# A change to a kernel

A Trainium2 kernel in raw Bass. Each change is traced through the code before it is run; then its result is given, and at the end why.

## The inputs

From the reference program:

~~~python
D_MODEL = 1024
BATCH = 1
SEQ = 256
DEPTH = 2
GRID_W = 64
CTX_LEN = 256
N_MIXERS = 3
Q_BLOCK = 128
ROPE_THETA = 10000.0
NORM_EPS = 1e-6
N_MOD = 6
MLA_HEADS = 8
MLA_Q_LORA = 512
MLA_KV_LORA = 256
MLA_NOPE = 128
MLA_ROPE = 64
MLA_V = 128
CONV_WIDTH = 3
CONV_DIM = D_MODEL
GQA_HEADS = 16
GQA_KV_HEADS = 8
GQA_HEAD_DIM = 128
MOE_GROUPS = 4
MOE_EXPERTS_PER_GROUP = 8
MOE_EXPERTS = MOE_GROUPS * MOE_EXPERTS_PER_GROUP
MOE_TOP_K = 2
MOE_FF = 512
MOE_BLOCK = 128
N_A_LAYERS = DEPTH // 2
N_B_LAYERS = DEPTH - N_A_LAYERS
RMS_EPS = 1e-6
GATED_NORM_EPS = 1e-5
SSM_EXPAND = 2
SSM_D_INNER = SSM_EXPAND * D_MODEL
SSM_HEAD_DIM = 64
SSM_N_HEADS = SSM_D_INNER // SSM_HEAD_DIM
SSM_N_GROUPS = 8
SSM_D_STATE = 128
SSM_CONV = 4
SSM_CHUNK = 128
SSM_CONV_DIM = SSM_D_INNER + 2 * SSM_N_GROUPS * SSM_D_STATE
SSM_IN_DIM = SSM_D_INNER + SSM_CONV_DIM + SSM_N_HEADS
ATT_PATTERNS = ((128, 1), (512, 4), (2048, 16))
ATT_N_GROUPS = len(ATT_PATTERNS)
ATT_HEAD_DIM = 128
def setup_inputs(seed=0):
    out = dict(first_inputs(seed))
    for name, value in second_inputs(seed + 1).items():
        if name != "x":
            out[name + "_2"] = value
    return out
def setup_inputs(seed=0):
    import zlib
    import numpy as np
    out = dict(_drawn_inputs(seed))
    spreads = {}
    factors = {'mla_g_q': 8.0,
     'mla_g_kv': 5.9,
     'a_norm_2': 3.796,
     'ssm_conv_b_2': 4.102,
     'ssm_d_2': 53.328,
     'ssm_norm_2': 5.718,
     'kv_norm_2': 8.0,
     'b_norm_2': 8.0,
     'ffn_norm_2': 5.367}
    for name, (base, spread) in spreads.items():
        noise = np.random.default_rng([zlib.crc32(name.encode()), seed]).standard_normal(out[name].shape)
        drawn = base * np.exp(spread * noise) if base else spread * noise
        out[name] = __import__('jax').numpy.asarray(drawn.astype(out[name].dtype))
    for name, factor in factors.items():
        out[name] = (out[name] * factor).astype(out[name].dtype)
    return out
~~~

## The kernel

This version passes the check below. Parts that the changes do not touch are left out, as marked.

~~~python
import itertools
from contextlib import ExitStack
import numpy as np
import concourse.bass as bass
from concourse import mybir
from concourse.alu_op_type import AluOpType as ALU
F32 = mybir.dt.float32
F32R = mybir.dt.float32r
I32 = mybir.dt.int32
U32 = mybir.dt.uint32
ACT = mybir.ActivationFunctionType
AX = mybir.AxisListType
P = 128
BANK = 512
SLOT = 4096
RING = 6
HALF = SLOT // 2
D = 1024
KD = D // P
SEQ = 256
# ... lines 21 to 24 left out
MLA_NOPE = 128
MLA_ROPE = 64
# ... lines 27 to 37 left out
D_INNER = 2048
HEAD_P = 64
HEADS = D_INNER // HEAD_P
SSM_G = 8
STATE = 128
HG = HEADS // SSM_G
# ... lines 44 to 50 left out
ATT_D = 128
ROPE_DIM = ATT_D // 4
# ... lines 53 to 65 left out
    at, out = 0, {}
# ... lines 67 to 73 left out
    at, out = 0, {}
# ... lines 75 to 84 left out
    def up(self, *key):
        self.n += self.step
        if key:
            self.mark(*key)
        return self.sem, self.step
    def mark(self, *key):
        assert self.known or key not in self.values, key
        assert not self.known or self.values[key] == self.n, key
        self.values[key] = self.n
    def at(self, *key):
        return self.sem, self.values[key] if self.known else 1
# ... lines 96 to 101 left out
        self.engine, self.passed = engine, {}
    def wait_ge(self, sem, value):
        if value > self.passed.get(sem, 0):
            self.passed[sem] = value
            self.engine.wait_ge(sem, value)
# ... lines 107 to 117 left out
        self.tensor, self.size, self.at, self.rounded = tensor, size, 0, rounded
    def take_twins(self, *shape):
        at = self.at
        plain = self.take(*shape)
        self.at = at
# ... lines 123 to 125 left out
    def take(self, *shape, tensor=None):
        n = int(np.prod(shape))
        view = shaped((tensor or self.tensor)[:, self.at:self.at + n], shape)
        self.at += n
        assert self.at <= self.size, (self.at, self.size)
        return view
# ... lines 132 to 138 left out
def across(ap, n, dim=1):
    shape = list(ap.shape)
    return ap.unsqueeze(dim).broadcast_to([*shape[:dim], n, *shape[dim:]])
# ... lines 142 to 146 left out
        self.turn, self.held, self.emptied = 0, set(), [self.first] * len(self.psum)
    def next(self, signal, *key):
        while self.turn in self.held:
            self.turn = (self.turn + 1) % len(self.psum)
        b, self.turn = self.turn, (self.turn + 1) % len(self.psum)
        (before, name), self.emptied[b], self.table[key] = self.emptied[b], (signal, key), b
        return self.psum[b], before.at(*name)
# ... lines 154 to 157 left out
    def of(self, *key):
        return self.psum[self.table[key]]
# ... lines 160 to 162 left out
        self.slots, self.rounded = zip(*[k.twins(f"ring_{i}", [P, SLOT]) for i in range(RING)])
        self.landed = [k.counted(f"ring_landed_{i}", 16) for i in range(RING)]
# ... lines 165 to 167 left out
        self.number, self.half, self.freed = 0, 0, [(self.k.constants, ("constants",))] * RING
        self.halves = {}
# ... lines 170 to 172 left out
        self.halves = {}
    def half_of(self, area):
        return self.slots[area // 2][:, (area % 2) * HALF:(area % 2 + 1) * HALF]
class Chunk:
    def __init__(self, k, name, *pieces, split=True):
        self.k, self.ring, self.name, self.pieces, self.split = k, k.ring, name, pieces, split
        self.size = max(first + int(np.prod(shape)) for shape, first, *_ in pieces)
        self.number = 0
    def fetch(self, e, w):
        ring = self.ring
        self.number = ring.number
        slot = self.number % RING
        signal, key = ring.freed[slot]
        w.wait_ge(*signal.at(*key))
# ... lines 187 to 189 left out
        for shape, first, source, *part in self.pieces:
            view = shaped(ring.slots[slot][:, first:first + int(np.prod(shape))], shape)
            e.dma_start(part[0](view) if part else view, source).then_inc(*ring.landed[slot].up())
        ring.landed[slot].mark(self.name)
    def landed(self):
        return self.ring.landed[self.number % RING].at(self.name)
# ... lines 196 to 200 left out
    def high(self):
        return self.cut(self.ring.rounded, 1)
    def low(self):
        return self.cut(self.ring.rounded)
    def round_scalar(self, e, w):
        ring, n = self.ring, self.size
        w.wait_ge(*self.landed())
        signal, key = self.before
        w.wait_ge(*signal.at(*key))
        e.activation(ring.rounded[(self.number + 1) % RING][:, 0:n].bitcast(F32R), ring.slots[self.number % RING][:, 0:n],
                     ACT.Copy).then_inc(*self.k.act.up("high", self.name))
    def rest_vector(self, e, w):
        ring, slot, n = self.ring, self.number % RING, self.size
        w.wait_ge(*self.k.act.at("high", self.name))
# ... lines 215 to 220 stand in the diff
    def __init__(self, k, name, n_k, source):
        self.k, self.ring, self.name, self.n_k, self.source, self.number = k, k.ring, name, n_k, source, 0
        self.first = name[-1] * n_k
    def view(self):
        return self.ring.half_of(self.area).rearrange("p (k n) -> p k n", k=self.n_k)
    def fetch(self, e, w):
        ring = self.ring
        self.number, ring.half = ring.half, ring.half + 1
        self.area = self.number % (2 * RING)
        signal, key = ring.halves.get(self.area, ring.freed[self.area // 2])
        ring.halves[self.area] = (self.k.pe, ("half free", self.number))
        w.wait_ge(*signal.at(*key))
        e.dma_start(self.view(), self.source).then_inc(*ring.half_landed[self.area].up(self.name))
    def landed(self):
        return self.ring.half_landed[self.area].at(self.name)
class Modulation:
    def __init__(self, k, layer, first, steps, row):
        self.k, self.layer, self.first, self.end, self.row = k, layer, first, first + steps, row
# ... lines 239 to 243 left out
    def step_tensor(self, e, w, at, turn=True):
        k, chunk = self.k, self.chunks[at]
        bank, emptied = k.banks.next(k.act, "mod row", self.layer, at)
        w.wait_ge(*emptied)
        w.wait_ge(*chunk.landed())
# ... lines 249 to 256 left out
    def turn_tensor(self, e, w, at):
        k = self.k
        bank, emptied = k.banks.next(k.dve, "mod part", self.layer, at)
# ... lines 260 to 263 left out
        end.then_inc(*k.pe.up("mod turn", self.layer, at))
    def close_tensor(self, e, w):
        self.turn_tensor(e, w, self.end - 1)
    def step_scalar(self, e, w, at):
        k = self.k
        w.wait_ge(*k.pe.at("mod row", self.layer, at))
        if at - 2 >= self.first:
            w.wait_ge(*k.pe.at("mod turn", self.layer, at - 2))
        bank = k.banks.of("mod row", self.layer, at)
        e.activation(self.row(at), bank[:, :], ACT.Copy).then_inc(*k.act.up("mod row", self.layer, at))
    def step_vector(self, e, w, at):
        k, dve = self.k, self.k.dve
        parts = k.banks.of("mod part", self.layer, at)[:, :].rearrange("p (t j c) -> p t c j", t=4, j=4)[:, :, 0:2, :]
        w.wait_ge(*k.pe.at("mod turn", self.layer, at))
        e.tensor_reduce(k.mod[:, self.layer, 4 * at:4 * at + 4, :], parts, AX.X, ALU.add
                        ).then_inc(*dve.up("mod part", self.layer, at))
    def close_vector(self, e, w):
# ... lines 281 to 286 left out
        for which, (j, norm) in enumerate(((1, "norm_mix"), (4, "norm_ffn"))):
            if tiles.start <= j * KD and (j + 1) * KD <= tiles.stop:
                w.wait_ge(*dve.now())
                e.scalar_tensor_tensor(k.gain[:, self.layer, which, :, :], mod[:, j * KD:(j + 1) * KD, :], 1.0,
                                       along(k.col(norm)[:, self.layer, :], 2), ALU.add, ALU.mult
                                       ).then_inc(*dve.up("gain", self.layer, which))
class Squares:
    def __init__(self, k, name, T, buffers, per=1):
        self.k, self.name, self.T, self.buffers, self.per = k, name, T, buffers, per
    def square_scalar(self, e, w, n, value, ready):
        k = self.k
        w.wait_ge(*ready)
        if n >= 2:
            w.wait_ge(*k.pe.at("sum", self.name, n - 2))
        e.activation(self.buffers[n % 2], value, ACT.Square).then_inc(*k.act.up("square", self.name, n))
    def open_tensor(self, e, w):
        k = self.k
        _, emptied = k.banks.next(k.dve, "mean", self.name)
        k.banks.hold("mean", self.name)
        w.wait_ge(*emptied)
    def tile_tensor(self, e, w, n, final):
        k, buf = self.k, self.buffers[n % 2]
        w.wait_ge(*k.act.at("square", self.name, n))
# ... lines 310 to 314 left out
    def tokens_tensor(self, e, w, n, cols, final):
        k, buf = self.k, self.buffers[n % 2]
        w.wait_ge(*k.act.at("square", self.name, n))
# ... lines 318 to 325 left out
class Kernel:
# ... lines 327 to 333 left out
        self.banks = Banks(self.psum, (self.constants, ("constants",)))
        self.ring = Ring(self)
        self.layout, ncol = column_layout()
        self.row_at, nrow = row_layout()
        self.cols, self.rows = self.sb("cols", [P, ncol]), self.sb("rows", [P, nrow])
        self.mats = self.sb("mats", [P, len(MATS), P])
        self.X = self.sb("residual", [P, KD, SEQ + CTX])
# ... lines 341 to 343 left out
        self.gain = self.sb("gain", [P, 2, 2, KD, 2])
# ... lines 345 to 353 left out
        at = -(-self.nc.sbuf_base // 32) * 32
# ... lines 355 to 358 left out
    def col(self, name):
        at, shape = self.layout[name]
        return shaped(self.cols[:, at:at + int(np.prod(shape))], shape)
    def row(self, name):
        at, n = self.row_at[name]
# ... lines 364 to 380 left out
    def turn(self, e, out, in_, rows=P):
        return e.transpose(out, in_, self.mats[0:rows, 0, 0:rows])
    def product3(self, e, w, out, weights, values, n_k, ready, tiles=None, weights_move=False, start=True, stop=True):
        ends = []
        for n, (a, b) in enumerate(((0, 0), (0, 1), (1, 0))):
            w.wait_ge(*ready[a])
            for k in range(n_k):
                if tiles:
                    w.wait_ge(*tiles(b, k))
                lhs, rhs = (values[b](k), weights[a](k)) if weights_move else (weights[a](k), values[b](k))
                end = e.matmul(out, lhs.bitcast(F32R), rhs.bitcast(F32R), start=start and n == 0 and k == 0,
                               stop=stop and n == 2 and k == n_k - 1)
            ends.append(end)
        return ends
    def linear3_tensor(self, e, w, chunk, tag, first, n, values, n_k, T, empties, tiles=None, after=None):
        pe, (high,), (low,) = self.pe, chunk.high(), chunk.low()
        for t in range(n):
            bank, emptied = self.banks.next(empties(first + t), tag, first + t)
            w.wait_ge(*emptied)
            cols = slice(t * P, (t + 1) * P)
            ends = self.product3(e, w, bank[:, 0:T], (lambda k: high[:, k, cols], lambda k: low[:, k, cols]), values, n_k,
                                 chunk.ready(), tiles)
            if t == n - 1:
                ends[1].then_inc(*pe.up("free", chunk.number + 1))
# ... lines 405 to 409 left out
        bank, emptied = self.banks.next(self.dve, "mean", name)
# ... lines 411 to 433 left out
            e.tensor_tensor(low(k).bitcast(F32R), value(k), high(k), ALU.subtract).then_inc(*self.dve.up(tag, "low", k))
# ... lines 435 to 445 left out
    def modulated_parts_vector(self, e, w, tag, layer, T, high, low):
        halves = [(c, slice(c * SEQ, (c + 1) * SEQ)) for c in range(T // SEQ)]
# ... lines 448 to 460 left out
    def modulated_parts_scalar(self, e, w, tag, layer, T, high):
        for k in range(KD):
            for c in range(T // SEQ):
                cols = slice(c * SEQ, (c + 1) * SEQ)
# ... lines 465 to 468 left out
    def gated_vector(self, e, w, tag, m, T, layer, j):
        out = self.banks.of(tag, m)
        w.wait_ge(*self.pe.at(tag, m))
        for c in range(T // SEQ):
            cols = slice(c * SEQ, (c + 1) * SEQ)
# ... lines 474 to 507 left out
class Mla:
    def __init__(self, k):
        self.k, a, T = k, k.a, SEQ + CTX
        self.T, self.tables = T, k.counted("tables_landed", 16)
        ar = k.arena()
        self.CQ = ar.take(4, SEQ)
        ar.at = 0
        self.S = [ar.take(BANK) for _ in range(2)]
# ... lines 516 to 526 left out
        self.x_parts = (lambda i: x_high[:, i, :]), (lambda i: k.A_rounded[:, i, :])
# ... lines 528 to 542 left out
        for c in range(2):
            pieces, heads = [], slice(4 * c, 4 * c + 4)
# ... lines 545 to 556 left out
        for at in range(3):
# ... lines 558 to 567 left out
        for at in range(7, 12):
# ... lines 569 to 571 left out
    def tensor(self, e, w):
        k, T = self.k, self.T
        pe, act, dve, banks = k.pe, k.act, k.dve, k.banks
        k.mean_tensor(e, w, "mla in", k.A, KD, T, D)
        for at in range(4):
# ... lines 577 to 579 left out
        high, low = self.w_dkv.high(), self.w_dkv.low()
        for m in range(3):
            which, cols = (0, slice(m * P, (m + 1) * P)) if m < 2 else (1, slice(0, P))
            bank, emptied = banks.next(dve if m < 2 else act, "ckv", m)
            w.wait_ge(*emptied)
            ends = k.product3(e, w, bank[:, :], [lambda i, v=v: v[which][:, i, cols] for v in (high, low)], self.x_parts, KD,
# ... lines 586 to 679 left out
    def scalar(self, e, w):
        k, T = self.k, self.T
        pe, act, dve, banks = k.pe, k.act, k.dve, k.banks
        for at, n, view in ((0, SEQ, self.cos), (SEQ, SEQ, self.sin), (2 * SEQ, P, self.rot)):
# ... lines 684 to 688 left out
        for at in range(3):
# ... lines 690 to 709 left out
        scale = float(MLA_NOPE + MLA_ROPE) ** -0.5
# ... lines 711 to 753 left out
        k, T = self.k, self.T
        pe, act, dve, pool, banks = k.pe, k.act, k.dve, k.pool, k.banks
        k.mean_vector(e, w, "mla in", T, NORM_EPS)
        k.root_vector(e, w, "mla in", T)
        for at in range(3):
# ... lines 759 to 772 left out
        for buf, n_k, n, name, gain in ((self.CQ, 4, SEQ, "cq", "g_q"), (self.CKV, 2, T, "ckv", "g_kv")):
# ... lines 774 to 850 left out
class Moe:
    def __init__(self, k, layer, T, cap, before):
        self.k, self.layer, self.T, self.cap, self.before, a = k, layer, T, cap, before, k.a
# ... lines 854 to 860 left out
        ar = k.arena()
        self.table = ar.take(EXPERTS, 2, NT)
        self.column = ar.take(2, NT)
        self.slots, self.zero = ar.take(P), ar.take(P)
# ... lines 865 to 881 left out
        self.both, self.tmp = ar.take(NT, EXPERTS), ar.take(NT, EXPERTS)
# ... lines 883 to 890 left out
        self.gate, self.up = (a[n][layer].rearrange("x (h p j) n -> x p h j n", h=2, p=P) for n in ("moe_w_gate", "moe_w_up"))
# ... lines 892 to 898 left out
        self.key = ("moe", layer)
# ... lines 900 to 912 left out
        for name, cols in (("moe_w_group", slice(0, GROUPS)), ("moe_w_expert", slice(GROUPS, GROUPS + EXPERTS))):
# ... lines 914 to 940 left out
    def gate_up_tensor(self, e, bank, x, n, gate, up):
        cap, ends = self.cap, [None, None]
# ... lines 943 to 966 left out
        k, layer, T, NT, key = self.k, self.layer, self.T, self.NT, self.key
        pe, act, dve, pool, banks = k.pe, k.act, k.dve, k.pool, k.banks
# ... lines 969 to 975 left out
        bank, emptied = banks.next(dve, key, "logits")
# ... lines 977 to 998 left out
        bank, emptied = banks.next(dve, key, "ranks")
# ... lines 1000 to 1081 left out
        k, layer, T, NT, cap, key = self.k, self.layer, self.T, self.NT, self.cap, self.key
        pe, act, dve, banks = k.pe, k.act, k.dve, k.banks
# ... lines 1084 to 1141 left out
        k, layer, T, NT, cap, key = self.k, self.layer, self.T, self.NT, self.cap, self.key
        pe, act, dve, banks = k.pe, k.act, k.dve, k.banks
# ... lines 1144 to 1219 left out
        bank = banks.of(key, "ranks")
# ... lines 1221 to 1284 left out
        k, at = self.k, self.k.X[:, m, 0:self.T]
# ... lines 1286 to 1302 left out
    def more_views(self):
        slots = self.k.ring.slots
# ... lines 1305 to 1317 left out
                                    ).then_inc(self.more["landed"].sem, 16)
                    e.dma_start(self.more_views()[2].rearrange("p (k n) -> p k n", k=KF),
                                self.down[bass.ds(x, 1)].rearrange("x p k n -> p (x k) n")
                                ).then_inc(self.more["landed"].sem, 16)
# ... lines 1322 to 1326 left out
        gate, up, down = (view.rearrange("p (k n) -> p k n", k=n) for view, n in zip(self.more_views(), (KD, KD, KF)))
# ... lines 1328 to 1424 left out
class Conv:
    def __init__(self, k, before):
        self.k, self.before, a = k, before, k.a
        ar = k.arena()
# ... lines 1429 to 1432 left out
        self.w_out = [k.weights(("conv out", n), a["conv_w_out"][0], KD, n * 512, 512) for n in range(2)]
        self.x_parts = k.parts_of_A()
# ... lines 1435 to 1444 left out
        k, T = self.k, SEQ
        act, dve, banks = k.act, k.dve, k.banks
        k.meet(w, self.before)
        for chunk, (part, first) in zip(self.w_in, self.tiles):
# ... lines 1449 to 1460 left out
    def scalar(self, e, w):
        k, T = self.k, SEQ
        pe, act, dve, banks, taps = k.pe, k.act, k.dve, k.banks, k.col("conv_w")
# ... lines 1464 to 1466 left out
        def halve(m):
            w.wait_ge(*dve.at(("conv", 0), m))
            e.activation(self.Z_high[:, m, :].bitcast(F32R), self.Z[:, m, :], ACT.Copy).then_inc(*act.up("z high", m))
        for n, (part, first) in enumerate(self.tiles):
            (self.w_in + self.w_out)[n + 1].round_scalar(e, w)
            for m in range(first, first + 4):
                if part == 1:
                    w.wait_ge(*pe.at(("conv", 1), m))
                    e.activation(self.C[:, m, :], banks.of(("conv", 1), m)[:, 0:T], ACT.Copy).then_inc(*act.up(("conv", 1), m))
# ... lines 1476 to 1488 left out
    def vector(self, e, w):
        k, T = self.k, SEQ
        pe, act, dve, pool, banks, taps = k.pe, k.act, k.dve, k.pool, k.banks, k.col("conv_w")
# ... lines 1492 to 1494 left out
        def halve(m):
            w.wait_ge(*act.at("z high", m))
            e.tensor_tensor(self.Z_low[:, m, :].bitcast(F32R), self.Z[:, m, :], self.Z_high[:, m, :], ALU.subtract
                            ).then_inc(*dve.up("z low", m))
        w.wait_ge(*pool.at("conv pads"))
        for n, (part, first) in enumerate(self.tiles):
# ... lines 1501 to 1532 left out
class Between:
# ... lines 1534 to 1552 left out
    def vector(self, e, w):
        k, gain = self.k, self.k.col("final_1")
# ... lines 1555 to 1564 left out
class Ssm:
    def __init__(self, k, before):
# ... lines 1567 to 1571 left out
        self.pad = SSM_CONV - 1
        self.PB, self.acc = ar.take(4, SEQ + self.pad), ar.take(4, SEQ)
        self.dt, self.acs, self.eacs, self.adt = (ar.take(NC, HEADS) for _ in range(4))
        self.t1, self.t2, self.tail = ar.take(NC, HEADS), ar.take(NC, HEADS), ar.take(HEADS)
# ... lines 1576 to 1585 stand in the diff
        self.w_xbc = [k.weights(("ssm xbc", n), w_in, KD, D_INNER + n * 512, 512) for n in range(8)]
        dt_cols = w_in.rearrange("(k p) n -> p k n", p=P)[:, :, D_INNER + 4096:D_INNER + 4096 + HEADS]
        self.w_dt = Chunk(k, "ssm dt", ((KD, HEADS), 0, dt_cols))
        self.w_out = [k.weights(("ssm out", n), a["ssm_w_out_2"][0], 16, n * 256, 256) for n in range(4)]
        self.squares = Squares(k, "ssm out", SEQ, [k.rstd[:, 0:SEQ], k.rstd[:, SEQ:]])
    def prepare_scalar(self, e, w):
        self.w_xbc[0].round_scalar(e, w)
    def prepare_vector(self, e, w):
        self.w_xbc[0].rest_vector(e, w)
    def by_tokens(self, c):
        return [lambda i, x=x: x(i)[:, c * P:(c + 1) * P] for x in self.x_parts]
# ... lines 1597 to 1600 left out
    def by_head(self, view):
        return view.rearrange("p m (h d) -> p m h d", d=HEAD_P)
    def along_heads(self, row, grp):
        return along(row[:, grp * HG:(grp + 1) * HG].rearrange("p (m h) -> p m h", m=2), HEAD_P)
# ... lines 1605 to 1625 stand in the diff
        w.wait_ge(*emptied)
        w.wait_ge(*k.dve.at("ssm adt"))
        n = self.NC * HEADS
        e.matmul(bank[:, 0:n], k.mat("upto"), self.adt.rearrange("p c h -> p (c h)"), start=True, stop=True)
        e.matmul(bank[:, P:P + HEADS], k.mat("ones"), self.adt[:, 0, :], start=True, stop=True).then_inc(*k.pe.up("ssm sums"))
# ... lines 1631 to 1648 left out
    def scores_tensor(self, e, w, s):
        k = self.k
        grp, c = divmod(s, self.NC)
        cols = slice(c * P, (c + 1) * P)
# ... lines 1653 to 1660 left out
        e.matmul(bank[:, :], k.mat("ones"), self.R[s % 2], start=True, stop=True).then_inc(*k.pe.up("decay", s))
    def z_tensor(self, e, w, s):
# ... lines 1663 to 1670 left out
        for i in range(12 * half, 12 * half + 12):
            (a, b), j = ((0, 0), (0, 1), (1, 0))[i // KD], i % KD
            w.wait_ge(*chunk.ready()[a])
            end = e.matmul(bank[:, :], values[b](j).bitcast(F32R), parts[a][:, j, :].bitcast(F32R), start=i == 0,
                           stop=i == 3 * KD - 1)
            if c == self.NC - 1 and i == 2 * KD - 1:
                end.then_inc(*pe.up("free", chunk.number + 1))
        if half:
            end.then_inc(*pe.up("ssm z", n, c))
            if c == self.NC - 1:
                pe.mark("free", chunk.number)
# ... lines 1682 to 1684 left out
    def sums_of_step_tensor(self, e, w, s):
        k, pe, banks = self.k, self.k.pe, self.k.banks
        grp, c = divmod(s, self.NC)
        bank, emptied = banks.next(k.dve, "diag", s)
        w.wait_ge(*emptied)
        w.wait_ge(*k.pool.at("xc", s))
# ... lines 1691 to 1697 stand in the diff
            bank, emptied = banks.next(k.act, "state", grp)
            w.wait_ge(*emptied)
            w.wait_ge(*k.act.at("bt", grp // 4))
            w.wait_ge(*k.pool.at("xd", grp))
            e.matmul(bank[:, 0:256], self.BT[:, grp * STATE:(grp + 1) * STATE], self.XD, start=True, stop=True
# ... lines 1703 to 1721 left out
    def first_out_tensor(self, e, w, tiles, final):
        k, pe, chunk = self.k, self.k.pe, self.w_out[0]
        parts, values = (chunk.high()[0], chunk.low()[0]), self.y_parts()
        for m in range(2):
# ... lines 1726 to 1730 left out
            ends = []
            for n, (a, b) in enumerate(((0, 0), (0, 1), (1, 0))):
                w.wait_ge(*chunk.ready()[a])
# ... lines 1734 to 1738 left out
            if final:
                if m == 1:
                    ends[1].then_inc(*pe.up("free", chunk.number + 1))
                ends[2].then_inc(*pe.up("ssm out", m))
                k.banks.drop("ssm out", m)
        if final:
            pe.mark("free", chunk.number)
    def tensor(self, e, w):
        k, T = self.k, SEQ
        pe, act, dve = k.pe, k.act, k.dve
        k.meet(w, self.before)
        for n, chunk in enumerate(self.w_xbc):
            k.linear3_tensor(e, w, chunk, "ssm xbc", 4 * n, 4, self.x_parts, KD, T, lambda m: act,
# ... lines 1752 to 1757 stand in the diff
                self.xs_tensor(e, w, n - 1)
        self.bt_tensor(e, w)
        self.scores_tensor(e, w, 0)
# ... lines 1761 to 1783 left out
    def scalar(self, e, w):
# ... lines 1785 to 1793 left out
        def xs(q, c):
            w.wait_ge(*pe.at("xs", q, c))
            e.activation(self.of_pair(q, c), banks.of("xs", q, c)[:, :].rearrange("p (m d) -> p m d", m=4), ACT.Copy
                         ).then_inc(*act.up("xs", q, c))
        w.wait_ge(*pool.at("ssm pads"))
        for m in range(32):
            if m % 4 == 0:
                for chunk in self.next_chunks(m // 4):
# ... lines 1802 to 1812 stand in the diff
                w.wait_ge(*dve.at("ssm sums"))
                e.activation(self.tail, self.tail, ACT.Exp).then_inc(*act.up("tail"))
                e.activation(self.eacs, self.acs, ACT.Exp).then_inc(*act.up("eacs"))
            if m >= 4:
# ... lines 1817 to 1819 left out
            e.activation(self.PB[:, m % 4, self.pad:], banks.of("ssm xbc", m)[:, 0:T], ACT.Copy
                         ).then_inc(*act.up("ssm xbc", m))
            w.wait_ge(*act.now())
            e.activation(self.acc[:, m % 4, :], self.PB[:, m % 4, 0:T], ACT.Copy, scale=taps[:, m, 0:1]
# ... lines 1824 to 1828 left out
        for q in range(2):
            w.wait_ge(*pe.at("bt", q))
            e.activation(self.BT[:, q * 512:(q + 1) * 512], banks.of("bt", q)[:, :], ACT.Copy).then_inc(*act.up("bt", q))
        def scores(s):
# ... lines 1833 to 1835 left out
            e.activation(self.CB[s % 2], banks.of("cb", s)[:, 0:P], ACT.Copy).then_inc(*act.up("cb", s))
            w.wait_ge(*dve.at("decay", s))
            e.activation(self.E[s % 2], self.E[s % 2], ACT.Exp).then_inc(*act.up("decay", s))
# ... lines 1839 to 1843 left out
        def square(n):
            for c in range(NC):
                w.wait_ge(*(pool if n < 3 else dve).at("gated", n, c))
                for j in range(2):
                    if n or c:
# ... lines 1849 to 1854 stand in the diff
            e.activation(ss, ss, ACT.Sqrt).then_inc(*act.up("ssm root", n))
        scores(0)
        for s in range(self.steps):
            if s + 1 < self.steps:
                scores(s + 1)
# ... lines 1860 to 1868 stand in the diff
                    w.wait_ge(*pe.at("off", grp - 1))
                e.activation(self.PREV, banks.of("state", grp)[:, 0:256], ACT.Copy).then_inc(*act.up("state", grp))
# ... lines 1871 to 1876 stand in the diff
            for m in (2 * n - 2, 2 * n - 1):
                if m >= 0:
                    self.squares.square_scalar(e, w, m, k.X[:, m, 0:T], dve.at("ssm out", m))
        self.then.prepare_scalar(e, w)
        for m in (6, 7):
            self.squares.square_scalar(e, w, m, k.X[:, m, 0:T], dve.at("ssm out", m))
# ... lines 1883 to 1891 left out
    def scale(self, e, w, engine, n):
# ... lines 1893 to 1897 left out
    def vector(self, e, w):
        k, NC, T = self.k, self.NC, SEQ
        pe, act, dve, pool, banks = k.pe, k.act, k.dve, k.pool, k.banks
        dt, t1, t2, adt, acs = self.dt, self.t1, self.t2, self.adt, self.acs
# ... lines 1902 to 1932 left out
        def cumulated():
            bank = banks.of("ssm sums")
            w.wait_ge(*pe.at("ssm sums"))
            e.tensor_copy(acs.rearrange("p c h -> p (c h)"), bank[:, 0:NC * HEADS]).then_inc(*dve.up())
            tt(self.tail, bank[:, P:P + HEADS], acs[:, 0, :], ALU.subtract, "ssm sums")
        taps = k.col("ssm_conv_w")
        for m in range(32):
            if m % 4 == 0:
                for chunk in self.next_chunks(m // 4):
                    chunk.rest_vector(e, w)
            buf = self.acc[:, m % 4, :]
            w.wait_ge(*act.at("ssm tap", m))
            for j in range(1, SSM_CONV):
                if j > 1:
                    w.wait_ge(*dve.now())
# ... lines 1948 to 1958 stand in the diff
        def decay(s):
            grp, c = divmod(s, NC)
            if s >= 2:
                w.wait_ge(*pe.at("diag", s - 2))
            w.wait_ge(*pe.at("decay", s))
# ... lines 1964 to 1978 stand in the diff
            w.wait_ge(*pool.at("skip", s))
            w.wait_ge(*pe.at("diag", s))
            e.tensor_tensor(y, banks.of("diag", s)[:, 0:256].rearrange("p (m d) -> p m d", m=2), y, ALU.add
                            ).then_inc(*dve.up("diag", s))
            if c:
# ... lines 1984 to 1986 left out
                for h in range(HG):
                    head, y1 = grp * HG + h, y[:, h // 2, h % 2 * HEAD_P:(h % 2 + 1) * HEAD_P]
                    end = e.scalar_tensor_tensor(y1, banks.of("off", grp)[:, h * HEAD_P:(h + 1) * HEAD_P],
# ... lines 1990 to 1992 left out
        def mean(n):
            ss = self.ss[:, :, 2 * n:2 * n + 2]
            w.wait_ge(*act.at("ssm square", n, NC - 1, 1))
            e.tensor_scalar(ss, ss, 1.0 / 256.0, GATED_EPS, ALU.mult, ALU.add).then_inc(*dve.up("ssm mean", n))
        def invert(n):
            ss = self.ss[:, :, 2 * n:2 * n + 2]
            w.wait_ge(*act.at("ssm root", n))
            e.reciprocal(ss, ss).then_inc(*dve.up("ssm norm", n))
        gain = k.col("ssm_norm")
        highs, lows = self.y_parts()
        def part(n):
            for q in (2 * n, 2 * n + 1):
# ... lines 2005 to 2014 stand in the diff
                dve.mark("ssm y", q)
        decay(0)
        weigh(0)
        for s in range(self.steps):
            if s + 1 < self.steps:
                decay(s + 1)
# ... lines 2021 to 2028 stand in the diff
        self.gate(e, w, dve, 3)
        mean(3)
        invert(3)
        w.wait_ge(*dve.now())
        self.scale(e, w, dve, 3)
        part(3)
        for n in range(4):
            if n < 3:
                self.w_out[n + 1].rest_vector(e, w)
# ... lines 2038 to 2044 left out
    def gpsimd(self, e, w):
# ... lines 2046 to 2050 left out
        def ramp(s):
            grp, c = divmod(s, NC)
            if s >= 2:
                w.wait_ge(*pe.at("decay", s - 2))
# ... lines 2055 to 2057 left out
        def values(s):
# ... lines 2059 to 2064 left out
            if c == 0:
# ... lines 2066 to 2069 left out
                e.tensor_tensor(self.by_head(self.XD), xc, self.along_heads(self.tail, grp), ALU.mult).then_inc(*pool.up("xd", grp))
            e.tensor_tensor(x, x, self.along_heads(k.row("d_skip"), grp), ALU.mult).then_inc(*pool.up("skip", s))
        def masked(s):
            w.wait_ge(*act.at("cb", s))
            if s >= 2:
                w.wait_ge(*dve.at("weighted", s - 2))
            e.tensor_tensor(self.CB_masked[s % 2], self.CB[s % 2], upto, ALU.mult).then_inc(*pool.up("masked", s))
# ... lines 2077 to 2094 left out
class Ffn:
# ... lines 2096 to 2117 left out
    def tensor(self, e, w):
# ... lines 2119 to 2121 left out
        for n, chunk in enumerate(self.w_up):
            parts = chunk.high(), chunk.low()
            for t in range(2):
                bank, emptied = banks.next(act, key, "up", 2 * n + t)
                w.wait_ge(*emptied)
                for j in range(2):
                    weights = [lambda i, v=v: v[j][:, i, t * P:(t + 1) * P] for v in parts]
                    ends = k.product3(e, w, bank[:, j * T:(j + 1) * T], weights, self.x_parts, KD, chunk.ready(),
                                      k.norm_tiles(key))
                if t == 1:
                    ends[1].then_inc(*pe.up("free", chunk.number + 1))
                ends[2].then_inc(*pe.up(key, "up", 2 * n + t))
# ... lines 2134 to 2139 left out
        for n, (chunk, (first, n_k)) in enumerate(zip(self.w_down, self.down)):
            (high,), (low,), final = chunk.high(), chunk.low(), n + 1 == len(self.down)
            for m in range(KD):
# ... lines 2143 to 2145 left out
                ends = k.product3(e, w, outs[m][:, 0:T], weights, values, n_k, chunk.ready(), h_ready, start=n == 0, stop=final)
                if m == KD - 1:
                    ends[1].then_inc(*pe.up("free", chunk.number + 1))
                    ends[2].then_inc(*pe.up("free", chunk.number))
                    if final:
                        pe.mark(key, "out", m)
                elif final:
                    ends[2].then_inc(*pe.up(key, "out", m))
# ... lines 2154 to 2159 left out
    def scalar(self, e, w):
# ... lines 2161 to 2164 left out
        def make_h(m):
# ... lines 2166 to 2169 left out
            e.activation(self.H_high[:, m, :].bitcast(F32R), self.H[:, m, :], ACT.Copy).then_inc(*act.up(key, "h high", m))
# ... lines 2171 to 2238 left out
class Dilated:
    def __init__(self, k, before):
# ... lines 2241 to 2251 left out
        plain, rounded = (x.rearrange("p k t -> p (k t)") for x in (k.A, k.A_rounded))
# ... lines 2253 to 2265 left out
        scale = float(ATT_D) ** -0.5
# ... lines 2267 to 2286 left out
    def tensor(self, e, w):
# ... lines 2288 to 2298 left out
        def heads(n, last):
# ... lines 2300 to 2303 left out
            for j in range(2):
                cols = slice((t + j) * P, (t + j + 1) * P)
                ends = k.product3(e, w, bank[:, j * T:(j + 1) * T], (lambda i: high[:, i, cols], lambda i: low[:, i, cols]),
# ... lines 2307 to 2314 left out
        def tokens(chunk, cols, dst_at):
            (high,), (low,), n = chunk.high(), chunk.low(), cols.stop - cols.start
            for c in range(2):
                bank, emptied = banks.next(act, "att v", dst_at, c)
                w.wait_ge(*emptied)
                ends = k.product3(e, w, bank[:, 0:n], (lambda i: high[:, i, cols], lambda i: low[:, i, cols]),
                                  [lambda i, x=x: x(i)[:, c * P:(c + 1) * P] for x in self.k_parts], KD, chunk.ready(),
                                  weights_move=True)
# ... lines 2323 to 2439 left out
    def vector(self, e, w):
        k, T, R = self.k, SEQ, ROPE_DIM
# ... lines 2442 to 2466 left out
        def softmax(h, q):
# ... lines 2468 to 2470 left out
            for first, count in self.score_banks(q):
                lo, size = first * n, count * n
# ... lines 2473 to 2482 left out
        def values(h, q):
            out, cols = banks.of("att o", h, q)[:, 0:P], slice(q * P, (q + 1) * P)
# ... lines 2485 to 2507 left out
class Finish:
# ... lines 2509 to 2520 left out
    def vector(self, e, w):
        k, gain = self.k, self.k.col("final_2")
# ... lines 2523 to 2613 left out
def _vectors(v):
# ... lines 2615 to 2625 left out
    cols = np.concatenate([parts[n].reshape(P, -1) for n in column_layout()[0]], axis=1)
# ... lines 2627 to 2651 left out
~~~

## The check

Each version is built for the chip and then run in the instruction-level simulator with its race detector on. The run must end, and the outputs must be finite and agree with the reference within bounds. A version can fail by a data race, a semaphore race, a deadlock, NaN or inf, wrong values, a read of memory that it has not written, or a refusal by the build. The simulator fills memory that was never written with NaN and refuses most reads of bytes that still belong to an earlier tile. The race detector takes semaphore waits and drains, with what follows from them, as order. Queue order serves between TensorE's matmuls and transposes, except in the row-tile case below; on another engine it does not order a compute instruction's write after an earlier compute instruction's read, whatever the distance. It also counts as data races, when nothing orders them, two engines on one PSUM bank and 32-partition quadrant, reads included; two matmuls from different row tiles of one tiling mode into one bank and quadrant; and two Pool instructions in which different Q7 cores both read or both write the same 16 partitions, the cores being counted from each operand's start partition. A wait on an engine's compute instruction covers its earlier compute instructions. Most reads of SBUF or PSUM bytes last written under another tensor's name are refused, padding included.

## Change 1, to the kernel above

~~~diff
--- before.py
+++ after.py
@@ -215,6 +215,23 @@
         e.tensor_tensor(ring.rounded[slot][:, 0:n].bitcast(F32R), ring.slots[slot][:, 0:n],
                         ring.rounded[(self.number + 1) % RING][:, 0:n], ALU.subtract
                         ).then_inc(*self.k.dve.up("low", self.name))
+    def round_piece_scalar(self, e, w, q):
+        ring, cols = self.ring, slice(q * self.size // 4, (q + 1) * self.size // 4)
+        w.wait_ge(*self.landed())
+        signal, key = self.before
+        w.wait_ge(*signal.at(*key))
+        e.activation(ring.rounded[(self.number + 1) % RING][:, cols].bitcast(F32R), ring.slots[self.number % RING][:, cols],
+                     ACT.Copy).then_inc(*self.k.act.up("high", self.name, q))
+        if q == 3:
+            self.k.act.mark("high", self.name)
+    def rest_piece_vector(self, e, w, q):
+        ring, slot, cols = self.ring, self.number % RING, slice(q * self.size // 4, (q + 1) * self.size // 4)
+        w.wait_ge(*self.k.act.at("high", self.name, q))
+        e.tensor_tensor(ring.rounded[slot][:, cols].bitcast(F32R), ring.slots[slot][:, cols],
+                        ring.rounded[(self.number + 1) % RING][:, cols], ALU.subtract
+                        ).then_inc(*self.k.dve.up("low", self.name, q))
+        if q == 3:
+            self.k.dve.mark("low", self.name)
     def ready(self):
         return self.k.act.at("high", self.name), self.k.dve.at("low", self.name)
 class Half:
@@ -1576,10 +1593,12 @@
         self.neg_a, self.ss = ar.take(HEADS), ar.take(NC, SSM_G)
         self.BT = self.PB.rearrange("p a b -> p (a b)")[:, 0:SSM_G * STATE]
         idle = lambda n: k.X[:, 2 * n:2 * n + 2, SEQ:]
-        self.R, self.E = [idle(0), idle(1)], [idle(2), idle(3)]
-        self.CB, self.CB_masked = [ar.take(P), ar.take(P)], [ar.take(P), ar.take(P)]
-        self.XC, self.XD = [ar.take(2, P), ar.take(2, P)], ar.take(2, P)
+        halves = lambda m: k.X[:, m, SEQ:].rearrange("p (a t) -> p a t", a=2)
+        self.R, self.E = [idle(0), idle(1)], [ar.take(HG, P), ar.take(HG, P)]
+        self.CB, self.CB_masked = ([halves(m)[:, n, :] for n in range(2)] for m in (4, 5))
+        self.XC, self.XD = [halves(6), halves(7)], ar.take(2, P)
         self.PREV, self.squared = ar.take(2 * P), [ar.take(2, P), ar.take(2, P)]
+        self.by_heads = ar.take(SEQ)
         self.x_parts = k.parts_of_A()
         w_in = a["ssm_w_in_2"][0]
         self.w_z = [k.weights(("ssm z", n), w_in, KD, n * 512, 512) for n in range(4)]
@@ -1605,21 +1624,28 @@
     def y_parts(self):
         return (lambda i: self.XBC_rounded[:, i, :]), (lambda i: self.Z_low[:, :, i * P:(i + 1) * P])
     def y_ready(self, part, i):
-        return self.k.dve.at("ssm y low" if part else "ssm y high", i)
+        return self.k.dve.at("ssm y low", i) if part else self.k.act.at("ssm y high", i)
     def sync(self, e, w):
         for chunk in self.w_xbc[:1] + [self.w_dt] + self.w_xbc[1:] + self.w_z + self.w_out:
             chunk.fetch(e, w)
     def dt_tensor(self, e, w):
         k, pe = self.k, self.k.pe
+        bank, emptied = k.banks.next(k.act, "ssm dt heads")
+        w.wait_ge(*emptied)
+        (high,), (low,) = self.w_dt.high(), self.w_dt.low()
+        ends = k.product3(e, w, bank[0:HEADS, 0:SEQ], (lambda i: high[:, i, :], lambda i: low[:, i, :]), self.x_parts, KD,
+                          self.w_dt.ready())
+        ends[1].then_inc(*pe.up("free", self.w_dt.number + 1))
+        ends[2].then_inc(*pe.up("ssm dt heads"))
+        pe.mark("free", self.w_dt.number)
+    def dt_turn_tensor(self, e, w):
+        k = self.k
         bank, emptied = k.banks.next(k.dve, "ssm dt")
         w.wait_ge(*emptied)
-        (high,), (low,) = self.w_dt.high(), self.w_dt.low()
+        w.wait_ge(*k.act.at("ssm dt heads"))
         for c in range(self.NC):
-            ends = k.product3(e, w, bank[:, c * HEADS:(c + 1) * HEADS], (lambda i: high[:, i, :], lambda i: low[:, i, :]),
-                              self.by_tokens(c), KD, self.w_dt.ready(), weights_move=True)
-        ends[1].then_inc(*pe.up("free", self.w_dt.number + 1))
-        ends[2].then_inc(*pe.up("ssm dt"))
-        pe.mark("free", self.w_dt.number)
+            end = k.turn(e, bank[:, c * HEADS:(c + 1) * HEADS], self.by_heads[0:HEADS, c * P:(c + 1) * P], HEADS)
+        end.then_inc(*k.pe.up("ssm dt"))
     def sums_tensor(self, e, w):
         k = self.k
         bank, emptied = k.banks.next(k.dve, "ssm sums")
@@ -1691,7 +1717,7 @@
         w.wait_ge(*k.dve.at("weighted", s))
         for h in range(HG):
             m, cols = h // 2, slice(h % 2 * HEAD_P, (h % 2 + 1) * HEAD_P)
-            end = e.matmul(bank[:, h * HEAD_P:(h + 1) * HEAD_P], self.E[s % 2][:, m, h % 2 * P:(h % 2 + 1) * P],
+            end = e.matmul(bank[:, h * HEAD_P:(h + 1) * HEAD_P], self.E[s % 2][:, h, :],
                            self.XC[s % 2][:, m, cols], start=True, stop=True)
         end.then_inc(*pe.up("diag", s))
         if c == 0:
@@ -1752,6 +1778,8 @@
                              k.norm_tiles("ssm x") if n == 0 else None)
             if n == 0:
                 self.dt_tensor(e, w)
+            if n == 1:
+                self.dt_turn_tensor(e, w)
             if n == 4:
                 self.sums_tensor(e, w)
             if 1 <= n <= 4:
@@ -1802,11 +1830,15 @@
                     chunk.round_scalar(e, w)
             if m in (8, 9, 12, 13, 16, 17, 20, 21):
                 xs(m // 4 - 2, m % 4)
-            if m == 10:
+            if m == 4:
+                w.wait_ge(*pe.at("ssm dt heads"))
+                e.activation(self.by_heads[0:HEADS, :], banks.of("ssm dt heads")[0:HEADS, 0:T], ACT.Copy
+                             ).then_inc(*act.up("ssm dt heads"))
+            if m == 13:
                 w.wait_ge(*dve.at("ssm abs"))
                 e.activation(self.t1, self.t1, ACT.Exp, scale=-1.0).then_inc(*act.up("ssm exp"))
                 e.activation(self.neg_a, k.row("a_log"), ACT.Exp).then_inc(*act.up("ssm a"))
-            if m == 14:
+            if m == 16:
                 w.wait_ge(*dve.at("ssm one"))
                 e.activation(self.acs, self.t2, ACT.Ln).then_inc(*act.up("ssm log"))
             if m == 26:
@@ -1849,6 +1881,13 @@
                         w.wait_ge(*act.at("ssm square", *((n, 0) if c else (n - 1, 1)), j))
                     e.activation(self.squared[j], self.of_group(2 * n + j, c), ACT.Square,
                                  accum_out=self.ss[:, c, 2 * n + j:2 * n + j + 1]).then_inc(*act.up("ssm square", n, c, j))
+        gain, highs = k.col("ssm_norm"), self.y_parts()[0]
+        def high(n):
+            for q in (2 * n, 2 * n + 1):
+                w.wait_ge(*pe.at("ssm y", q))
+                for i in (2 * q, 2 * q + 1):
+                    e.activation(highs(i).bitcast(F32R), banks.of("ssm y", q)[:, i % 2 * T:(i % 2 + 1) * T], ACT.Copy,
+                                 scale=gain[:, i:i + 1]).then_inc(*act.up("ssm y high", i))
         def root(n):
             ss = self.ss[:, :, 2 * n:2 * n + 2]
             w.wait_ge(*dve.at("ssm mean", n))
@@ -1860,9 +1899,8 @@
             grp, c = divmod(s, NC)
             if s >= 4:
                 n = s // 4 - 1
-                (z, square, root, lambda n: None)[s % 4](n)
-            if s % 4 == 0:
-                (self.w_z[1:] + self.w_out[:1])[s // 4].round_scalar(e, w)
+                (z, square, root, high)[s % 4](n)
+            (self.w_z[1:] + self.w_out[:1])[s // 4].round_piece_scalar(e, w, s % 4)
             if c == 0:
                 w.wait_ge(*pe.at("state", grp))
                 if grp:
@@ -1871,6 +1909,7 @@
         z(3)
         square(3)
         root(3)
+        high(3)
         for n in range(4):
             if n:
                 self.w_out[n].round_scalar(e, w)
@@ -1948,11 +1987,11 @@
                 e.scalar_tensor_tensor(buf, self.PB[:, m % 4, j:j + T], taps[:, m, j:j + 1], buf, ALU.mult, ALU.add
                                        ).then_inc(*dve.up())
             dve.mark("ssm taps", m)
-            if m == 7:
+            if m == 9:
                 raw_dt()
-            if m == 11:
+            if m == 13:
                 correction()
-            if m == 15:
+            if m == 16:
                 softplus()
             if m == 23:
                 cumulated()
@@ -1964,15 +2003,14 @@
             w.wait_ge(*dve.at("ssm sums"))
             for h in range(HG):
                 head = grp * HG + h
-                end = e.tensor_scalar(self.E[s % 2][:, h // 2, h % 2 * P:(h % 2 + 1) * P],
-                                      banks.of("decay", s)[:, h * P:(h + 1) * P], acs[:, c, head:head + 1], 0.0,
-                                      ALU.subtract, ALU.min)
+                end = e.tensor_scalar(self.E[s % 2][:, h, :], banks.of("decay", s)[:, h * P:(h + 1) * P],
+                                      acs[:, c, head:head + 1], 0.0, ALU.subtract, ALU.min)
             end.then_inc(*dve.up("decay", s))
         def weigh(s):
-            e4 = self.E[s % 2].rearrange("p m (h t) -> p m h t", h=2)
+            e4 = self.E[s % 2]
             w.wait_ge(*act.at("decay", s))
             w.wait_ge(*pool.at("masked", s))
-            e.tensor_tensor(e4, e4, across(across(self.CB_masked[s % 2], 2), 2), ALU.mult).then_inc(*dve.up("weighted", s))
+            e.tensor_tensor(e4, e4, across(self.CB_masked[s % 2], HG), ALU.mult).then_inc(*dve.up("weighted", s))
         def add(s):
             grp, c = divmod(s, NC)
             y = self.of_group(grp, c)
@@ -2005,10 +2043,7 @@
                 w.wait_ge(*pe.at("ssm y", q))
                 out = banks.of("ssm y", q)
                 for i in (2 * q, 2 * q + 1):
-                    e.tensor_scalar(highs(i).bitcast(F32R), out[:, i % 2 * T:(i % 2 + 1) * T], gain[:, i:i + 1], None, ALU.mult
-                                    ).then_inc(*dve.up("ssm y high", i))
-                for i in (2 * q, 2 * q + 1):
-                    w.wait_ge(*dve.at("ssm y high", i))
+                    w.wait_ge(*act.at("ssm y high", i))
                     e.scalar_tensor_tensor(lows(i).bitcast(F32R), out[:, i % 2 * T:(i % 2 + 1) * T].rearrange("p (c t) -> p c t", c=NC),
                                            gain[:, i:i + 1], highs(i).rearrange("p (c t) -> p c t", c=NC), ALU.mult, ALU.subtract
                                            ).then_inc(*dve.up("ssm y low", i))
@@ -2021,8 +2056,7 @@
             add(s)
             if s + 1 < self.steps:
                 weigh(s + 1)
-            if s % 4 == 0:
-                (self.w_z[1:] + self.w_out[:1])[s // 4].rest_vector(e, w)
+            (self.w_z[1:] + self.w_out[:1])[s // 4].rest_piece_vector(e, w, s % 4)
             if s >= 4:
                 n = s // 4 - 1
                 (lambda n: None, mean, invert, part)[s % 4](n)
~~~

### Trace

1. The diff, in order.
   - `Chunk`: adds `round_piece_scalar` and `rest_piece_vector`, working on quarters of ring slots `number` and `number + 1`, with per-quarter keys on act and dve.
   - `Ssm.__init__`: `E` moves from `k.X` to the arena. `CB`, `CB_masked` and `XC` move from the arena to `k.X[:, 4..7, SEQ:]`. `by_heads` is added.
   - `y_ready`: high parts are now signalled by act.
   - `dt_tensor`: result by heads, `bank[0:32, 0:256]`. `dt_turn_tensor` is new and transposes it into bank "ssm dt".
   - Diag matmul, `decay`, `weigh`: new `E` indexing.
   - `tensor`: `dt_turn_tensor` at n == 1.
   - `scalar`: copy at m == 4, exp moved 10 to 13, log 14 to 16. Adds `high(n)`, piecewise rounding each step, and `high(3)` at the tail.
   - `vector`: `raw_dt` 7 to 9, `correction` 11 to 13, `softplus` 15 to 16. `part` loses its high write and waits on act. `rest_piece_vector` runs each step.

2. Pieces. The size of `w_z` is 8*512 = 4096 and of `w_out` 16*256 = 4096, so the quarters are 0:1024 up to 3072:4096. Could low quarter q spoil a plain read under another name? `rest_piece_vector` writes `rounded[slot][:, cols]` and reads only `slots[slot][:, cols]`. The scalar side for q+1 also reads only its own columns. The quarters are disjoint, so each plain quarter is read before it is replaced. `mark("high", self.name)` at q == 3 takes the value of the last `up`, and `ready()` waits for that value. This closes.

3. X views. `halves(m)` is [P, 2, 128]. CB sits in tile 4, CB_masked in 5, XC in 6 and 7, and `R` keeps tiles 0..3. The residual writes named in the code cover `0:T` with T = 256, so they are disjoint. `XC[s % 2]` has m in 0..1 and 128 columns, the same shape as before. `E` is [P, 4, 128]: `decay` fills h = 0..3, `weigh` broadcasts CB_masked over HG = 4, and the matmul takes `[:, h, :]`. The head order matches `banks.of("decay", s)[:, h * P:...]`.

4. Space. Removed: CB 256, CB_masked 256, XC 512 = 1024 floats. Added: E 1024, by_heads 256. Growth is 1024 bytes per partition. The arena size and the first takes are in left-out lines, so the total cannot be formed.

5. dt by heads. The stationary operand is [128, 32] and the moving operand is `x_parts(i)`, which `linear3_tensor` already writes into `bank[:, 0:T]` with T = 256. The output is `bank[0:32, 0:256]`, and `start` falls only on the first of 24 matmuls. ACT waits `pe.at("ssm dt heads")` at m == 4 and writes `by_heads[0:32]`. PE waits `act.at("ssm dt heads")` and transposes [32, 128] with a 32-row identity into [128, 32], twice, both from row 0. Is any partition of by_heads read unwritten? No: both sides use 0:HEADS. Does PE wait in a circle? PE reaches the turn after chunk 1, while ACT's m == 4 needs only PE's chunk 0 and dt. No circle.

6. dt chain on ACT and DVE. DVE reads the raw dt at m = 9, and ACT takes the exp at the head of m = 13, before its tap 13. DVE corrects after taps 13, ACT takes the log at the head of m = 16, and DVE runs softplus after taps 16. PE waits for "ssm adt" after chunk 4 (m 16..19). Each wait names something earlier on the other queue. The bodies of the DVE helpers are left out, but only their positions changed.

7. Piecewise rounding and PE. At s = 3 the last quarter of `w_z[1]` is produced. At s = 7 ACT runs `scores(8)`, `high(0)`, then quarter 3 of `w_z[2]`. Could `high(0)`, waiting for `pe.at("ssm y", 0)`, hold back a chunk PE needs before that transpose? PE's step loop is left out, so this is undecided and the verdict does not use it.

8. `high` operands. ACT reads PSUM fp32, takes a [P, 1] scale from `ssm_norm`, and writes SBUF through float32r. These are legal places for ScalarE. PE waits `act.at("ssm y high", i)` through `y_ready`. The low part on DVE reads `highs(i)` after `w.wait_ge(*act.at("ssm y high", i))`. The SBUF data dependences hold.

9. PSUM bank shared by `high` and `part`. One bank "ssm y", q holds both i = 2q (columns 0:256) and i = 2q+1 (256:512), on all partitions. ACT issues, for each q:
   `e.activation(highs(i)..., banks.of("ssm y", q)[:, i % 2 * T:(i % 2 + 1) * T], ...)` for i = 2q, then 2q+1, with no wait between. DVE issues, for i = 2q, `w.wait_ge(*act.at("ssm y high", i))` and reads `out[:, 0:256]` of the same bank. Can DVE's read for 2q meet ACT's read for 2q+1? The Trainium skill's PSUM page says that ScalarE and VectorE reads of one bank and quadrant collide, disjoint columns included.

10. Trip s = 7 (n = 0, q = 0, 1). ACT order: high 0, 1, 2, 3, then `round_piece_scalar(..., 3)`. DVE order: `add(7)`, `weigh(8)`, `rest_piece_vector(..., 3)`, then `part(0)`. The rest piece waits `act.at("high", self.name, 3)`, which ACT signals after all four high copies, and a wait covers earlier instructions. DVE therefore reads the banks only after ACT has finished with them. The same holds at s = 11 and s = 15. The conflict closes there by that line.

11. Last trip (n = 3, q = 6, 7), outside the loop. ACT: `z(3)`, `square(3)`, `root(3)`, `high(3)`, then for n = 1..3 `w_out[n].round_scalar`. DVE: `gate`, `mean(3)`, `invert(3)`, a wait on its own count, `scale`, `part(3)`, and only afterwards `self.w_out[n + 1].rest_vector(e, w)`. The latest ACT value visible in DVE's stream before `part(3)` is "ssm root" 3, from `invert`, which precedes `high(3)`. With v as the value of ("ssm y high", 12):
   - ACT: copy 12 on bank y6, count v; copy 13 on bank y6, count v+1.
   - DVE: waits `pe.at("ssm y", 6)` and act >= v, then reads y6 columns 0:256 for i = 12.
   
   DVE's read is released at v, while ACT's copy 13 reads y6 columns 256:512. DVE's wait for v+1 comes only before i = 13. ACT's copy 13 waits for nothing from DVE. The two reads touch one bank and all four quadrants with no order either way.

12. Could another edge order that pair? ACT's next wait is for PE "ssm y" 7, after copy 13, so it orders nothing for DVE's i = 12. PE's y6 count was reached before both. The old code did both passes on DVE, so the bank had one reader engine; the removed block took that with it. The same pattern repeats on bank y7 with copies 14 and 15.

13. Weighing. The arena total and PE's step loop remain unseen risks: a build refusal from 1 KiB of growth, or a stall from `high` standing before the rounding piece. Neither is shown. The certain fault is step 11: ACT's copy 13 and DVE's low part 12 read the same PSUM bank unordered, after the steps where the rest piece's wait happened to protect them. The race detector should report a bank conflict between Activation and Vector in the final `part(3)`.

Verdict before the run: it fails with a data race (chance of passing: 6 in 100).

### Result

The version failed with a data race.

~~~text
PsumBankConflict: PSUM bank conflict (core 0): DVE READ(bank_2) and the earlier Activation READ(bank_2) both use PSUM bank 2, partitions 0-31, and nothing orders them: the earlier instruction is Activation instruction #722 and engine DVE is only synchronized with Activation instructions through #721.
Prior Instruction I-15597 : ACT Activation out=[dt.float32r@arena_rounded_56_set+7424:[[17504, 128], [1, 256]]] in=[dt.float32@bank_2_set+256:[[512, 128], [1, 256]], 0, dt.float32@cols_set+363:[[674, 128], [1, 1]], 0] func=ActivationFunctionType.Copy  update:S[scalar_done]++1
Current Instruction I-18622 : DVE TensorScalarPtr wait:S[scalar_done]>=711 out=[dt.float32r@arena_rounded_56_set+1536:[[17504, 128], [2048, 2], [1, 128]]] in=[dt.float32@bank_2_set:[[512, 128], [1, 256]], dt.float32@cols_set+362:[[674, 128], [1, 1]], dt.float32@arena_rounded_56_set+7168:[[17504, 128], [1, 256]]] op0=AluOpType.mult reverse0=False op1=AluOpType.subtract reverse1=False apply_transpose=False is_tensor_scalar_addr=False is_scalar_tensor_tensor=True is_tensor_tensor_scan=False negate_second_output=False  update:S[vector_done]++1
~~~

## Trying a fix

Step 11 found it: Activation #722, reading `bank_2_set+256` with gain column 363, is copy 13; DVE's instruction, with gain column 362, is low part 12. DVE's wait for 711 on `scalar_done` orders it only through #721, copy 12.

~~~diff
--- before.py
+++ after.py
@@ -2044,5 +2044,5 @@
                 out = banks.of("ssm y", q)
                 for i in (2 * q, 2 * q + 1):
-                    w.wait_ge(*act.at("ssm y high", i))
+                    w.wait_ge(*act.at("ssm y high", 2 * q + 1))
                     e.scalar_tensor_tensor(lows(i).bitcast(F32R), out[:, i % 2 * T:(i % 2 + 1) * T].rearrange("p (c t) -> p c t", c=NC),
                                            gain[:, i:i + 1], highs(i).rearrange("p (c t) -> p c t", c=NC), ALU.mult, ALU.subtract
~~~

DVE now waits for the second high copy of bank q before either low part reads it, so both Activation reads come first, on banks y6 and y7 alike. `high(3)` waits for PE alone and nothing from `part(3)`, so no circle is added, and no space or count changes. The run had reached the last `part`; what remains is a later fault hidden in left-out lines, which seems unlikely. Chance of passing: 91 in 100.

The patched version passed the check.

The run confirms that waiting for copy `2 * q + 1` removes the conflict and that no second fault shows in the simulator; the patched version was not run on a chip. The patch cures the fault: ACT's second read of the bank now comes before either DVE read. It gives up the overlap of copy 2q+1 with low part 2q, which was the fault itself. No part of the change is lost.

## Why change 1 failed

The deciding rule, in the check's text and in the Trainium skill's PSUM page, is that two engines may not use one bank and quadrant together, reads included; the page measured it for disjoint columns too.

In the earlier kernel DVE made the high parts itself, so in these passes each "ssm y" bank had one reader engine.

A chip would be harmed when the reads overlap: the page measured ScalarE-read against VectorE-read raising `PSUM_COLLISION` with wrong data.

The trace in hindsight. The trace's forecast was right. Step 11 decided it, and step 10 explains why the loop trips did not report first.

Step 11 also leaned on `scale` and `gate`, whose bodies are left out; the message's "only synchronized with Activation instructions through #721" confirms that they supply no later wait. Steps 4, 6 and 7 rested partly on left-out lines. The patched version keeps the arena growth, the shifted dt chain and `high` before the rounding piece, so in the simulator none of these causes a build refusal or a stall. Step 2 is wrong that `rest_piece_vector` reads only `slots[slot][:, cols]`: it also reads the high quarter in `rounded[(self.number + 1) % RING][:, cols]`. Its wait for `act.at("high", self.name, q)` orders that read after ACT's write, so the step's conclusion stands.

To carry over. When one of two passes over a PSUM bank moves to another engine, check that every access by one engine is ordered, either way round, with every access by the other in the same bank and 32-partition quadrant, reads and disjoint columns included. A wait for the value consumed may cover only the columns that produced it. Check the unrolled tail apart from the loop, where an unrelated wait may supply the order.
